# A change to a kernel

A Trainium2 kernel in raw Bass. Each change is traced through the code before it is run; then its result is given, and at the end why.

## The inputs

From the reference program:

~~~python
D_MODEL = 1024
BATCH = 1
SEQ = 1024
DEPTH = 2
GRID_W = 64
CTX_LEN = 256
N_MOD = 6
EPS = 1e-6
ROPE_BASE = 10000.0
QBLK = 128
NEG_INF = -1e30
A_HEADS = 12
A_NOPE = 64
A_ROPE = 32
A_QK = A_NOPE + A_ROPE
A_V = 64
A_Q_LORA = 256
A_KV_LORA = 128
A_IN = A_Q_LORA + A_KV_LORA + A_ROPE
B_GROUPS = 4
B_GDIM = 64
B_WIDTH = B_GROUPS * B_GDIM
EVEN_IN = A_IN + B_WIDTH
EVEN_MIX = A_HEADS * A_V + B_WIDTH
C_HEADS = 12
C_KV_HEADS = 4
C_GROUP = C_HEADS // C_KV_HEADS
C_HDIM = 64
C_WINDOW = 128
C_QW = C_HEADS * C_HDIM
C_KW = C_KV_HEADS * C_HDIM
D_GROUPS = 4
D_GDIM = 64
D_WIDTH = D_GROUPS * D_GDIM
D_WINDOWS = (2, 4, 8, 16)
ODD_IN = C_QW + 2 * C_KW + D_WIDTH
ODD_MIX = C_QW + D_WIDTH
D_FF = 2816
CONV_W = 3
N_EVEN = (DEPTH + 1) // 2
N_ODD = DEPTH // 2
kernel_name = 'hybrid_mla_fnet_swa_pool_dit'
_drawn_inputs = setup_inputs
def setup_inputs(seed: int = 0) -> dict:
    key = jax.random.key(seed)
    ks = iter(jax.random.split(key, 32))
    D = D_MODEL
    def nrm(shape, scale):
        return jax.random.normal(next(ks), shape, jnp.float32) * scale
    def gain(shape):
        return 1.0 + nrm(shape, 0.02)
    return {
        'x': nrm((BATCH, SEQ, D), 1.0),
        'c': nrm((BATCH, D), 1.0),
        'ctx': nrm((BATCH, CTX_LEN, D), 1.0),
        'c_ctx': nrm((D,), 1.0),
        'mod_w': nrm((DEPTH, D, N_MOD * D), 0.5 * D ** -0.5),
        'mod_b': nrm((DEPTH, N_MOD * D), 0.01),
        'norm1_g': gain((DEPTH, D)),
        'norm2_g': gain((DEPTH, D)),
        'mla_w_in': nrm((N_EVEN, D, EVEN_IN), D ** -0.5),
        'mla_cq_g': gain((N_EVEN, A_Q_LORA)),
        'mla_ckv_g': gain((N_EVEN, A_KV_LORA)),
        'mla_w_uq': nrm((N_EVEN, A_Q_LORA, A_HEADS * A_QK), A_Q_LORA ** -0.5),
        'mla_w_ukv': nrm((N_EVEN, A_KV_LORA, A_HEADS * (A_NOPE + A_V)), A_KV_LORA ** -0.5),
        'mla_q_g': gain((N_EVEN, A_QK)),
        'mla_k_g': gain((N_EVEN, A_QK)),
        'fnet_w': nrm((N_EVEN, B_GROUPS, B_GDIM, B_GDIM), B_GDIM ** -0.5),
        'even_w_out': nrm((N_EVEN, EVEN_MIX, D), EVEN_MIX ** -0.5),
        'win_w_in': nrm((N_ODD, D, ODD_IN), D ** -0.5),
        'win_q_g': gain((N_ODD, C_HDIM)),
        'win_k_g': gain((N_ODD, C_HDIM)),
        'win_sink': nrm((N_ODD, C_KV_HEADS, C_GROUP), 0.5),
        'pool_w': nrm((N_ODD, D_GROUPS, D_GDIM, D_GDIM), D_GDIM ** -0.5),
        'pool_scale': 0.5 + nrm((N_ODD, D_WIDTH), 0.1),
        'odd_w_out': nrm((N_ODD, ODD_MIX, D), ODD_MIX ** -0.5),
        'ffn_up': nrm((DEPTH, D, 2 * D_FF), D ** -0.5),
        'ffn_conv_w': nrm((DEPTH, CONV_W, 2 * D_FF), CONV_W ** -0.5),
        'ffn_conv_b': nrm((DEPTH, 2 * D_FF), 0.01),
        'ffn_down': nrm((DEPTH, D_FF, D), D_FF ** -0.5),
    }
def setup_inputs(seed=0):
    import zlib
    import numpy as np
    out = dict(_drawn_inputs(seed))
    spreads = {}
    factors = {'ctx': 3.727,
     'mod_b': 4.363,
     'norm1_g': 8.0,
     'norm2_g': 6.51,
     'mla_cq_g': 8.0,
     'mla_ckv_g': 8.0,
     'mla_q_g': 8.0,
     'mla_k_g': 8.0,
     'win_q_g': 8.0,
     'win_k_g': 8.0,
     'win_sink': 8.0,
     'pool_scale': 4.642,
     'ffn_conv_b': 8.0}
    for name, (base, spread) in spreads.items():
        noise = np.random.default_rng([zlib.crc32(name.encode()), seed]).standard_normal(out[name].shape)
        drawn = base * np.exp(spread * noise) if base else spread * noise
        out[name] = __import__('jax').numpy.asarray(drawn.astype(out[name].dtype))
    for name, factor in factors.items():
        out[name] = (out[name] * factor).astype(out[name].dtype)
    return out
~~~

## The kernel

This version passes the check below. Parts that the changes do not touch are left out, as marked.

~~~python
from contextlib import ExitStack, contextmanager
from itertools import count
import numpy as np
import concourse.bass as bass
from concourse import mybir
F32 = mybir.dt.float32
BF16 = mybir.dt.bfloat16
F32R = mybir.dt.float32r
ALU = mybir.AluOpType
ACT = mybir.ActivationFunctionType
AX_X = mybir.AxisListType.X
ds = bass.ds
P = 128
D = 1024
KT = D // P
SEQ, CTX = 1024, 256
T = SEQ + CTX
GRID_W = 64
# ... lines 19 to 21 left out
BANK = 512
CH = [(0, 512), (512, 1024), (1024, 1280)]
STREAMS = [(0, SEQ, 0), (SEQ, T, 1)]
A_HEADS, A_NOPE, A_ROPE, A_V = 12, 64, 32, 64
A_QK = A_NOPE + A_ROPE
A_SCALE = A_QK ** -0.5
C_HEADS, C_KV, C_HD = 12, 4, 64
C_GROUP = C_HEADS // C_KV
# ... lines 30 to 33 left out
C_IDENT, C_ONES, C_BONES, C_R0, C_R1, C_SEL, C_GE, C_LE, C_COSC, C_SINC = [i * P for i in range(10)]
N_CONST = 10 * P
# ... lines 36 to 38 left out
def constants():
# ... lines 40 to 60 left out
    def rope(dim):
        n = dim // 4
        inv = np.float32(10000.0) ** (-np.arange(n, dtype=np.float32) / np.float32(n))
        row, col = (t // GRID_W).astype(np.float32), (t % GRID_W).astype(np.float32)
# ... lines 65 to 84 left out
    half = np.array([1, 2, 4, 8])
# ... lines 86 to 89 left out
def program(nc, a, out):
    ctx = ExitStack()
    with ctx:
        def sb(name, shape, dt=F32):
            return ctx.enter_context(nc.sbuf_tensor(name, shape, dt))
        held = []
        def sem(name):
            held.append(nc.alloc_semaphore(name))
# ... lines 98 to 102 left out
        X = sb("X", [P, KT, T])
        cst = sb("cst", [P, N_CONST])
# ... lines 105 to 112 left out
        PS = ctx.enter_context(nc.psum_tensor("PS", [P, 8 * BANK], F32))
# ... lines 114 to 116 left out
        O_ACC = ARENA - T
        O_SQ = ARENA - 4 * T
# ... lines 119 to 125 left out
        def ps(bank, n, rows=slice(0, P)):
            return PS[rows, bank * BANK:bank * BANK + n]
        ident = cst[:, C_IDENT:C_IDENT + P]
        ones = cst[:, C_ONES:C_ONES + P]
# ... lines 130 to 132 left out
        def mods():
            NC = DEPTH * N_MOD * D // BANK
            with ExitStack() as c2:
                def tensor(name, shape, dt=F32):
                    return c2.enter_context(nc.sbuf_tensor("mod_" + name, shape, dt))
# ... lines 138 to 140 left out
                row = tensor("row", [4, 2, BANK])
                W = [tensor(f"w{b}", [P, KT, BANK]) for b in range(4)]
# ... lines 143 to 149 left out
                def at_least(eng, name, value):
                    if not (isinstance(value, int) and value <= 0):
                        eng.wait_ge(s[name], value)
# ... lines 153 to 167 left out
                def _(sp):
# ... lines 169 to 171 left out
                    def load(i, j):
                        at_least(sp, "low", 4 * i + j - 3)
                        sp.dma_start(W[j][:, :, :], a["mod_w"][ds(4 * i + j, 1)].rearrange("o p k n -> (o p) k n"))\
                            .then_inc(s[f"w{j}"], 16)
# ... lines 176 to 183 left out
                def _(act):
# ... lines 185 to 188 left out
                    def high(i, j):
# ... lines 190 to 219 left out
                def _(dve):
# ... lines 221 to 234 left out
                    def low(i, j):
# ... lines 236 to 238 left out
                    def add(i, j):
                        dve.wait_ge(s["cols"], 4 * i + j + 1)
                        dve.tensor_tensor(mod[:, ds(16 * i + 4 * j, 4), :],
                                          ps(4 + j % 2, 8).rearrange("p (x y) -> p x y", y=2),
                                          modb[:, ds(16 * i + 4 * j, 4), :], ALU.add).then_inc(s["out"], 1)
# ... lines 244 to 251 left out
        def split_norm(tag, layer, which, n, uh, ul, lnb, tt1):
            chunks = [c for c in CH if c[0] < n]
            streams = [x for x in STREAMS if x[0] < n]
            s = {n_: nc.alloc_semaphore(tag + n_) for n_ in ("sq", "sum", "acc", "ln", "rinv", "t", "uh", "ul")}
            acc = big(O_ACC, T)
            sq = [big(O_SQ + b * T, T) for b in range(2)]
            tt = [acc, tt1]
            class parts:
# ... lines 260 to 286 left out
                def add(dve, k):
                    dve.wait_ge(s["sq"], k + 1)
                    if k >= 2:
                        dve.wait_ge(s["sum"], k - 1)
                    dve.tensor_tensor(acc[:, :n], acc[:, :n], sq[k % 2][:, :n], ALU.add).then_inc(s["sum"], 1)
                def dve_apply(dve):
# ... lines 293 to 300 left out
                    for k in range(KT):
                        if k >= 2:
                            dve.wait_ge(s["ul"], k - 1)
                        for lo, hi, v in streams:
                            g = gsc[:, (2 * layer + which) * KT + k, v:v + 1]
                            op = dve.scalar_tensor_tensor(out=tt[k % 2][:, lo:hi], in0=X[:, k, lo:hi], scalar=g,
                                                          in1=lnb[:, lo:hi], op0=ALU.mult, op1=ALU.mult)
                        op.then_inc(s["t"], 1)
                        if k:
# ... lines 310 to 316 stand in the diff
                if after or n == 0:
                    yield range(n)
                else:
                    with eng.Fori(0, n) as i:
                        yield [i]
            W = [big(woff + b * D, KT, P) for b in range(2)]
            Wh = [place(tag + f"wh{b}", woff + (2 + b) * D, KT, P) for b in range(2)]
# ... lines 324 to 338 stand in the diff
                        act.wait_ge(s[f"w{b}"], 16 * i + 16)
                        act.wait_ge(s[f"mm{b}"], i)
                        act.activation(Wh[b][:, :, :], W[b], ACT.Copy).then_inc(s[f"high{b}"], 1)
                    if norm and norm.first:
                        for k in range(KT):
                            norm.square(act, k)
                    high(0, 0)
                    if norm:
                        norm.act_apply(act)
                    if source is not None:
                        for k in range(KT):
                            act.activation(rh[:, k, :], source[:, k, :], ACT.Copy).then_inc(s["srch"], 1)
                    def square(m):
                        if after and m >= 0:
                            act.wait_ge(s[f"taken{m % 2}"], m // 2 + 1)
# ... lines 354 to 382 left out
                def _(dve):
                    def low(b, i):
                        dve.wait_ge(s[f"high{b}"], i + 1)
                        dve.tensor_tensor(Wl[b][:, :, :], W[b], Wh[b][:, :, :].bitcast(F32), ALU.subtract)\
                            .then_inc(s[f"low{b}"], 1)
                    def store(b, i):
                        dve.wait_ge(s[f"mm{b}"], i + 1)
                        take(dve, 2 * i + b, PS[:, 3 * b * BANK:3 * b * BANK + tokens[b]])\
                            .then_inc(s[f"taken{b}"], 1)
                    if norm and norm.first:
                        for k in range(1, KT):
                            norm.add(dve, k)
                    low(0, 0)
                    if norm:
                        norm.dve_apply(dve)
                    if source is not None:
                        for k in range(KT):
# ... lines 400 to 405 stand in the diff
                    with each(dve, tiles // 2 - 1) as trips:
                        for i in trips:
                            low(1, i)
                            store(0, i)
                            add(2 * i - 1 if after else -1)
                            low(0, i + 1)
                            store(1, i)
                            add(2 * i if after else -1)
# ... lines 414 to 420 left out
            def take(dve, m, y):
                for lo, hi, v in [x for x in STREAMS if x[0] < tokens]:
                    xs = X[:, ds(m, 1), lo:hi].rearrange("p o n -> p (o n)")
                    op = dve.scalar_tensor_tensor(out=xs, in0=y[:, lo:hi], scalar=moda(layer, which, m, v), in1=xs,
                                                  op0=ALU.mult, op1=ALU.add)
                return op
# ... lines 427 to 431 left out
        def ffn(layer, n, norm, after=None):
# ... lines 433 to 436 left out
            with ExitStack() as c2:
# ... lines 438 to 446 left out
                W = [buf(KT, P) for b in range(2)]
# ... lines 448 to 464 left out
                def at_least(eng, name, value):
                    if not (isinstance(value, int) and value <= 0):
                        eng.wait_ge(s[name], value)
# ... lines 468 to 476 left out
                def _(sp):
                    def load(g, place):
                        t_, kind = PLACES[place % 4]
                        g = g + place // 4
                        at_least(sp, "lo", 4 * g + place % 4 - 1)
                        sp.dma_start(W[place % 2][:, :, :], a["w_up"][layer][ds(kind * FT + 2 * g + t_, 1)]
                                     .rearrange("o p (k n) -> (o p) k n", k=KT)).then_inc(s[f"w{place % 2}"], 16)
# ... lines 484 to 533 left out
                def _(act):
                    def high(g, place):
# ... lines 536 to 540 left out
                    def centre(g, place):
# ... lines 542 to 546 left out
                        act.activation((cg, cv)[kind][:, :], psv(UPB[kind]), ACT.Identity,
                                       scale=cw[:, ds(f, 1), 1], bias=cw[:, ds(f, 1), 3]).then_inc(s["cen"], 1)
# ... lines 549 to 585 left out
                def _(dve):
                    def low(g, place):
# ... lines 588 to 621 left out
                    def add(g, after=None):
                        at_least(dve, "acc", NO * g)
                        for r, (m, c) in enumerate(outs):
                            lo, hi = chunks[c]
                            dve.wait_ge(s["y"], NO * g + r + 1)
                            dve.scalar_tensor_tensor(out=X[:, m, lo:hi], in0=ps(DNB[r % 2], hi - lo),
                                                     scalar=moda(layer, 5, m, 0 if lo < SEQ else 1), in1=X[:, m, lo:hi],
                                                     op0=ALU.mult, op1=ALU.add).then_inc(s["acc"], 1)
                            if after and c == len(chunks) - 1 and m >= 2:
                                after.add(dve, m - 1)
                        if after:
                            after.add(dve, KT - 1)
# ... lines 634 to 653 left out
        O_MIX = KT * T
        O_H = O_MIX + KT * T
        O_A = O_H + 6 * T
        U = big(0, KT, T)
        MIX = big(O_MIX, KT, T)
        H = big(O_H, 6, T)
        def copy_take(dst, tokens):
# ... lines 661 to 667 stand in the diff
            o = O_A
            def take(*shape):
                nonlocal o
                v = big(o, *shape)
                o += int(np.prod(shape))
                return v
            sq = take(2, T)
# ... lines 675 to 684 left out
            ALT = take(HALF)
            DC = take(2, 2, CTX)
            assert o <= O_MIX + 6 * T
            COS, SIN, NYQ = slice(0, HALF), slice(HALF, 2 * HALF), slice(2 * HALF, 2 * HALF + 1)
# ... lines 689 to 695 stand in the diff
                def _(sp):
                    sp.dma_start(DF, a["dft"]).then_inc(s["df"], 16)
                    sp.dma_start(ALT[0:1, :], a["alt"]).then_inc(s["df"], 16)
                    sp.dma_start(wv, a["w_v0"]).then_inc(s["w"], 16)
                    sp.dma_start(DC, a["dftc"].rearrange("t p s n -> p t s n")).then_inc(s["dc"], 16)
# ... lines 701 to 707 stand in the diff
                    n = 0
                    for i, (tiles, width, _) in enumerate(parts):
                        for t_ in tiles:
                            if n >= 2:
                                act.wait_ge(s["acc"], n - 1)
                            act.activation(sq[:, n % 2, :], H[:, t_, :], ACT.Square).then_inc(s["sq"], 1)
                            n += 1
                        act.wait_ge(s["acc"], n)
                        if i:
                            act.wait_ge(s["rinv"], 1)
                        act.activation(lnb, PS[:, 3 * i * BANK:3 * i * BANK + T], ACT.Ln, bias=eps[:, 0:1],
                                       scale=1.0 / width).then_inc(s["ln"], 1)
                        act.wait_ge(s["ln"], i + 1)
                        act.activation(PS[:, 3 * i * BANK:3 * i * BANK + T], lnb, ACT.Exp, scale=-0.5)\
                            .then_inc(s["rinv"], 1)
# ... lines 723 to 804 left out
                def _(dve):
                    for p in range(2):
                        h = H[:, 4 + p, :]
                        dve.tensor_copy(E[:, p, 0:1], h[:, 0:1]).then_inc(s["eo"], 1)
# ... lines 809 to 812 left out
                    dve.tensor_copy(FW, ps(6, 4 * P).rearrange("p (x y) -> p x y", x=2)).then_inc(s["fwc"], 1)
# ... lines 814 to 838 left out
                    dve.tensor_copy(MIX[:, 6:8, HALF], ps(5, 2)).then_inc(s["yc"], 1)
                    dve.wait_ge(s["y"], 3)
                    dve.tensor_copy(MIX[:, 6:8, SEQ:T], ps(4, 2 * CTX).rearrange("p (x y) -> p x y", x=2))\
                        .then_inc(s["yc"], 1)
        def heads0():
            o = O_A
            def take(*shape):
                nonlocal o
                v = big(o, *shape)
                o += int(np.prod(shape))
# ... lines 849 to 857 stand in the diff
            sk = take(T)
            t1 = take(BANK)
# ... lines 860 to 893 stand in the diff
                    def load(p, b):
                        sp.dma_start(wq[b], a["wqk0"][ds(p, 1)].rearrange("o p n -> (o p) n")).then_inc(s[f"w{b}"], 16)
                    load(0, 0)
                    load(1, 1)
                    with sp.Fori(0, 5) as i:
                        sp.wait_ge(s["raw"], 12 * i + 6)
                        load(2 * i + 2, 0)
                        sp.wait_ge(s["raw"], 12 * i + 12)
                        load(2 * i + 3, 1)
                @block.gpsimd
                def _(pool):
                    pool.memset(sk[0:64, :], 0.0).then_inc(s["zero"], 1)
                    pool.wait_ge(s["zero"], 1)
# ... lines 907 to 950 stand in the diff
                        if w == 0:
                            pe.wait_ge(s[f"w{b}"], 16 * use + 16)
                            at_least(pe, "fin", p - 1)
                        at_least(pe, "sq", 6 * p + w)
                        if w < 3:
                            mm = pe.matmul(ps(RB, hi - lo, slice(0, 64)), wq[b][:, 192:256], H[:, 2, lo:hi],
# ... lines 957 to 962 left out
                    def squares(p, w):
                        lo, hi = CH[w % 3]
                        pe.wait_ge(s["sq"], 6 * p + w + 1)
                        at_least(pe, "out", 6 * p + w)
                        src = sk[0:A_QK, lo:hi] if w < 3 else sq[w % 2][0:A_QK, :hi - lo]
# ... lines 968 to 973 left out
                    def step(kind, n, p, b, use):
# ... lines 975 to 986 left out
                        if kind == "max" and n == 8:
                            for c in range(2):
                                pe.wait_ge(s["mc"], NM * p + 3 * n + c - 2)
                                pe.matmul(ps(RB + c, CTX), qb[0:A_QK, SEQ + c * P:SEQ + (c + 1) * P],
                                          kb[0:A_QK, SEQ:T], start=True, stop=True).then_inc(s["mx"], 1)
                        if kind == "row":
                            pe.wait_ge(s["mn"], p + 1)
                            for n in range(10):
                                mm = pe.matmul(ps(RB + n // 4, BANK, slice(96, 97))[:, (n % 4) * P:(n % 4 + 1) * P],
                                               mcb[:, n:n + 1], identb[:, :], start=True, stop=True)
                            mm.then_inc(s["mrow"], 1)
                    def head(h, b, use, prep, before):
                        for u in range(NU):
                            if u + 1 < NU:
                                qk(h, b, u + 1)
# ... lines 1002 to 1011 stand in the diff
                        pe.wait_ge(s["kr"], 1)
                        pe.wait_ge(s["zero"], 1)
                        mm = pe.matmul(ps(RB + c, hi - lo, slice(0, A_QK)), rot0[:, 1, :], sk[0:A_QK, lo:hi],
                                       start=True, stop=True)
                    mm.then_inc(s["krm"], 1)
# ... lines 1017 to 1030 stand in the diff
                        lo, hi = CH[w % 3]
                        n = hi - lo
                        act.wait_ge(s["raw"], 6 * p + w + 1)
                        if w < 3:
                            at_least(act, "out", 6 * p)
                            act.activation(kx[0:64, lo:hi], ps(RB, n, slice(0, 64)), ACT.Copy,
                                           scale=sml[0:64, W_G0 + 1:W_G0 + 2]).then_inc(s["rawc"], 1)
                            act.activation(sk[0:64, lo:hi], ps(RB, n, slice(0, 64)), ACT.Square).then_inc(s["sq"], 1)
# ... lines 1039 to 1048 left out
                    def inverse(p, w):
# ... lines 1050 to 1053 left out
                        act.activation(lnb[0:96, :n], ps(NB, n, slice(0, 96)), ACT.Ln, bias=eps[0:96, 0:1],
                                       scale=1.0 / A_QK).then_inc(s["ln"], 1)
                        act.wait_ge(s["ln"], 6 * p + w + 1)
                        act.activation(ps(NB, n, slice(0, 96)), lnb[0:96, :n], ACT.Exp, scale=-0.5)\
                            .then_inc(s["rinv"], 1)
                    def step(kind, n, p, b):
                        if kind == "prep":
                            if n < 6:
                                project(p, n)
                            if n:
                                inverse(p, n - 1)
                        if kind == "row":
# ... lines 1066 to 1099 stand in the diff
                    act.wait_ge(s["krt"], 1)
# ... lines 1101 to 1108 stand in the diff
                        head(2 * i + 2, 0, True, True)
                    head(LAST, 1, False, True)
                    inverse_sum(LAST)
                @block.vector
# ... lines 1113 to 1121 stand in the diff
                        g = sml[0:96, W_G0:W_G0 + 1]
                        norm_ = ps(NB, n, slice(0, 96))
                        if w < 3:
                            dve.wait_ge(s["rinv"], 6 * p + w + 1)
                            dve.tensor_tensor(ka[b][0:96, lo:hi], kx[0:96, lo:hi], norm_, ALU.mult)\
# ... lines 1127 to 1129 left out
                        if w == 5:
                            dve.wait_ge(s["rinv"], 6 * p + w + 1)
                            dve.scalar_tensor_tensor(out=qa[b][0:96, lo:hi], in0=x, scalar=g, in1=norm_,
                                                     op0=ALU.mult, op1=ALU.mult).then_inc(s["out"], 1)
                            return
                        v = 2 * p + w - 3
                        dve.wait_ge(s["sq"], 6 * p + w + 1)
# ... lines 1137 to 1148 left out
                    def step(kind, n, p, b):
                        if kind == "prep" and n:
                            unit(p, b, n - 1)
                        if kind == "max":
                            for c, (lo, hi) in enumerate(CH if n < 8 else CH[2:] * 2):
                                r = 3 * n + c
                                dve.wait_ge(s["mx"], NM * p + r + 1)
                                if r == 0:
                                    at_least(dve, "mn", p)
                                dve.reduce_max(mc[:, r:r + 1], ps(RB + c, hi - lo), AX_X).then_inc(s["mc"], 1)
                        if kind == "row":
                            dve.wait_ge(s["mc"], NM * p + NM)
                            at_least(dve, "mrow", p)
                            dve.tensor_reduce(mcb[:, 0:8], mc[:, 0:24].rearrange("p (x y) -> p x y", y=3), AX_X,
                                              ALU.max, negate=True)
                            dve.tensor_scalar(mcb[:, 8:10], mc[:, 24:26], -1.0, None, ALU.mult).then_inc(s["mn"], 1)
                    dve.wait_ge(s["tab"], 16)
                    dve.wait_ge(s["kr"], 1)
                    dve.scalar_tensor_tensor(out=kx[64:96, :], in0=sk[64:96, :], scalar=sml[64:96, W_G0 + 1:W_G0 + 2],
                                             in1=rope[64:96, 0, :], op0=ALU.mult, op1=ALU.mult).then_inc(s["krt"], 1)
                    dve.wait_ge(s["krm"], 1)
                    T_ = PS[64:96, RB * BANK:RB * BANK + T]
                    dve.tensor_tensor(T_, T_, rope[64:96, 1, :], ALU.mult).then_inc(s["krp"], 1)
                    dve.wait_ge(s["krt"], 1)
# ... lines 1173 to 1189 stand in the diff
        linear("in0_", a["w_in0"], halves, 6, (T, T), O_A + 2 * T, copy_take(H, T),
               norm=split_norm("n0_", 0, 0, T, *halves, big(O_A, T), big(O_A + T, T)))
        latents_and_fourier()
        heads0()
        recycle()
# ... lines 1195 to 1201 stand in the diff
        PAD = 8
        ZW = SEQ + 2 * PAD
        O_B = O_Z + 2 * ZW
        u1h, u1l = place("u1h", 0, KT, T), place("u1l", KT * T, KT, T)
        norm10 = split_norm("n1_", 1, 0, T, u1h, u1l, big(O_QK1, T), big(O_QK1 + T, T))
        ffn(0, T, norm0, after=norm10)
# ... lines 1208 to 1290 left out
        def heads1():
            free = [[KT * SEQ, O_QK1], [O_Z, ARENA]]
            def take(*shape):
                n = int(np.prod(shape))
                part = next(f for f in free if f[1] - f[0] >= n)
                part[0] += n
                return big(part[0] - n, *shape)
            qa = [[take(SEQ) for _ in range(C_GROUP)] for _ in range(2)]
            ka = [take(T) for _ in range(2)]
            pr = [take(BANK) for _ in range(2)]
            sq = [take(BANK) for _ in range(2)]
# ... lines 1302 to 1304 left out
            qb = [take(SEQ // 2).bitcast(BF16) for _ in range(C_GROUP)]
            kb = take(T // 2).bitcast(BF16)
# ... lines 1307 to 1310 left out
            lnr = take(SEQ)
            SB, TB, RB, NB = 4, 5, 6, 7
            WIN = [(max(t - 1, 0), min(t + 2, 8)) for t in range(8)]
            units = [(8, 0, 4), (8, 4, 8), (9, 0, 4), (9, 4, 8)] + [(t, *WIN[t]) for t in range(8)]
            NU = len(units)
# ... lines 1316 to 1330 left out
            with ExitStack() as c2:
# ... lines 1332 to 1336 left out
                def at_least(eng, name, value):
                    if value > 0:
                        eng.wait_ge(s[name], value)
# ... lines 1340 to 1379 left out
                def _(pe):
                    spreads = 0
                    def qk(g, j, u):
                        kt, q0, q1 = units[u]
# ... lines 1384 to 1396 left out
                    def pv(g, j, u):
                        kt, q0, q1 = units[u]
# ... lines 1399 to 1409 left out
                    def spread(idx, G):
                        nonlocal spreads
                        at_least(pe, "out", NW * G + min(max(idx - 1, 0), NW))
                        at_least(pe, "mr", C_GROUP * G + rows_before(idx))
                        pe.wait_ge(s["o"], 2 * spreads + 2)
                        pe.wait_ge(s["es"], spreads + 1)
                        for c in range(2):
                            mm = pe.matmul(ps(SB + c, BANK, slice(0, 64)), cst[0:97, C_SEL:C_SEL + 64],
                                           o97[0:97, c * BANK:(c + 1) * BANK], start=True, stop=True)
                        mm.then_inc(s["bc"], 1)
                        spreads += 1
                    def step(n, G):
# ... lines 1422 to 1470 left out
                def _(act):
                    def step(n, G):
                        if n < NW:
                            lo, hi = CH[prods[n][1]]
                            m = hi - lo
                            at_least(act, "nt", NW * G + n - 1)
                            act.activation(sq[n % 2][:, :m], QK1[:, 2 * G + prods[n][0], lo:hi], ACT.Square)\
                                .then_inc(s["sq"], 1)
                        if 0 < n < NW + 1:
                            w = n - 1
                            lo, hi = CH[prods[w][1]]
                            m = hi - lo
                            act.wait_ge(s["nt"], NW * G + w + 1)
                            at_least(act, "rinv", NW * G + w)
                            act.activation(lnb[:, :m], ps(NB, m), ACT.Ln, bias=eps[:, 0:1], scale=1.0 / C_HD)\
                                .then_inc(s["ln"], 1)
                            act.wait_ge(s["ln"], NW * G + w + 1)
                            act.activation(ps(NB, m), lnb[:, :m], ACT.Exp, scale=-0.5).then_inc(s["rinv"], 1)
                        kind, j, _ = order[n]
                        if kind == "row":
                            act.wait_ge(s["mrow"], C_GROUP * G + j + 1)
                            act.activation(qa[G % 2][j][64:65, :], PS[64:65, SB * BANK:SB * BANK + SEQ], ACT.Copy)\
                                .then_inc(s["mr"], 1)
# ... lines 1494 to 1499 left out
                        act.activation(pr[u % 2][:, :n], ps(u % 2, n), ACT.Exp, scale=C_SCALE).then_inc(s["P"], 1)
# ... lines 1501 to 1527 left out
                def _(dve):
                    heads = 0
                    def finish():
# ... lines 1531 to 1534 left out
                        half = 64 * (h % 2)
                        dve.tensor_tensor(MIX1[half:half + 64, h // 2, :], o97[0:64, :],
                                          PS[0:64, SB * BANK:SB * BANK + SEQ], ALU.mult).then_inc(s["fin"], 1)
                    def step(n, G):
# ... lines 1539 to 1591 left out
        linear("pool_", a["w_pool"], (u1h, u1l), 2, (SEQ, SEQ), O_B, pool_take,
               norm=norm10)
# ... lines 1594 to 1617 left out
    def tiles(m, width=P):
# ... lines 1619 to 1679 left out
~~~

## The check

Each version is built for the chip and then run in the instruction-level simulator with its race detector on. The run must end, and the outputs must be finite and agree with the reference within bounds. A version can fail by a data race, a semaphore race, a deadlock, NaN or inf, wrong values, a read of memory that it has not written, or a refusal by the build. The simulator fills memory that was never written with NaN and refuses most reads of bytes that still belong to an earlier tile. The race detector takes semaphore waits and drains, with what follows from them, as order. Queue order serves between TensorE's matmuls and transposes, except in the row-tile case below; on another engine it does not order a compute instruction's write after an earlier compute instruction's read, whatever the distance. It also counts as data races, when nothing orders them, two engines on one PSUM bank and 32-partition quadrant, reads included; two matmuls from different row tiles of one tiling mode into one bank and quadrant; and two Pool instructions in which different Q7 cores both read or both write the same 16 partitions, the cores being counted from each operand's start partition. A wait on an engine's compute instruction covers its earlier compute instructions. Most reads of SBUF or PSUM bytes last written under another tensor's name are refused, padding included.

## Change 1, to the kernel above

~~~diff
--- before.py
+++ after.py
@@ -310,7 +310,7 @@
                             rest(k - 1)
                     rest(KT - 1)
             return parts
-        def linear(tag, w, rhs, tiles, tokens, woff, take, source=None, norm=None, after=None):
+        def linear(tag, w, rhs, tiles, tokens, woff, take, source=None, norm=None, after=None, reload=False):
             rh, rl = rhs
             @contextmanager
             def each(eng, n):
@@ -324,15 +324,22 @@
             Wl = [place(tag + f"wl{b}", woff + (4 + b) * D, KT, P) for b in range(2)]
             with ExitStack() as c2:
                 s = {n: sem(tag + n) for n in
-                     ("srch", "srcl") + tuple(f"{n}{b}" for n in ("w", "high", "low", "mm", "taken") for b in range(2))}
+                     ("srch", "srcl", "x") + tuple(f"{n}{b}" for n in ("w", "high", "low", "mm", "taken") for b in range(2))}
                 block = c2.enter_context(nc.Block())
                 @block.sync
                 def _(sp):
-                    with sp.Fori(0, tiles // 2) as i:
-                        for b in range(2):
-                            sp.wait_ge(s[f"low{b}"], i)
-                            sp.dma_start(W[b], w[ds(2 * i + b, 1)].rearrange("o p (k n) -> (o p) k n", k=KT))\
-                                .then_inc(s[f"w{b}"], 16)
+                    def load(i, b):
+                        sp.dma_start(W[b], w[ds(2 * i + b, 1)].rearrange("o p (k n) -> (o p) k n", k=KT))\
+                            .then_inc(s[f"w{b}"], 16)
+                    load(0, 0)
+                    load(0, 1)
+                    if reload:
+                        sp.dma_start(X[:, :, :], a["xT"]).then_inc(s["x"], 16)
+                    if tiles > 2:
+                        with sp.Fori(1, tiles // 2) as i:
+                            for b in range(2):
+                                sp.wait_ge(s[f"low{b}"], i)
+                                load(i, b)
                 @block.scalar
                 def _(act):
                     def high(b, i):
@@ -400,6 +407,8 @@
                             dve.wait_ge(s["srch"], k + 1)
                             dve.tensor_tensor(rl[:, k, :], source[:, k, :], rh[:, k, :].bitcast(F32), ALU.subtract)\
                                 .then_inc(s["srcl"], 1)
+                    if reload:
+                        dve.wait_ge(s["x"], 16)
                     def add(m):
                         if after and m >= 1:
                             after.add(dve, m)
@@ -661,7 +670,7 @@
             def take(dve, m, y):
                 return dve.tensor_copy(dst[:, ds(m, 1), :tokens].rearrange("p o n -> p (o n)"), y)
             return take
-        V0 = U[:, :, :].rearrange("p k n -> p (k n)")[:, 0:10 * A_HEADS * 65]\
+        V0 = U[:, :, :].rearrange("p k n -> p (k n)")[:, 0:10 * A_HEADS * 64]\
             .rearrange("p (t h d) -> p t h d", t=10, h=A_HEADS)
         def latents_and_fourier():
             HALF = SEQ // 2
@@ -689,7 +698,7 @@
             parts = [((0, 1), 256, W_CQG), ((2,), 128, W_CKVG)]
             with ExitStack() as c2:
                 s = {n: sem("lf_" + n) for n in
-                     ("w", "df", "dc", "sq", "acc", "ln", "rinv", "u", "v", "vc", "one", "zero", "eo", "fw", "fwc",
+                     ("w", "df", "dc", "sq", "acc", "ln", "rinv", "u", "v", "vc", "zero", "eo", "fw", "fwc",
                       "ab", "abc", "y", "sbc", "yc")}
                 block = c2.enter_context(nc.Block())
                 @block.sync
@@ -701,7 +710,6 @@
                 @block.gpsimd
                 def _(pool):
                     pool.memset(O[:, :, 0:1], 0.0).then_inc(s["zero"], 1)
-                    pool.memset(V0[:, :, :, 64], 1.0).then_inc(s["one"], 1)
                 @block.scalar
                 def _(act):
                     act.preload_act_table_set("natural_log_exp_and_others")
@@ -849,9 +857,11 @@
                 return v
             qa = [take(T) for _ in range(2)]
             ka = [take(T) for _ in range(2)]
-            vs = [take(10, 65) for _ in range(2)]
+            vs = [take(10, 64) for _ in range(2)]
             wq = [take(256) for _ in range(2)]
-            pr = [take(BANK) for _ in range(2)]
+            Xf = X[:, :, :].rearrange("p k n -> p (k n)")
+            acc = [Xf[:, n * T:(n + 1) * T] for n in range(2)]
+            pr = [Xf[:, 2 * T + n * 2 * BANK:2 * T + (n + 1) * 2 * BANK] for n in range(3)]
             raw = [take(BANK) for _ in range(2)]
             sq = [take(BANK) for _ in range(2)]
             kx = take(T)
@@ -860,34 +870,40 @@
             lnb = take(BANK)
             mc = take(26)
             mcb = take(6).bitcast(BF16)
-            o65 = take(T)
+            osb = take(BANK + P)
             rope = H[:, 4:6, :]
             lnr = H[:, 3, :]
             Uf = U[:, :, :].rearrange("p k n -> p (k n)")
             qb = Uf[:, 7800:7800 + T // 2].bitcast(BF16)
             kb = Uf[:, 7800 + T // 2:7800 + T].bitcast(BF16)
-            NU = 22
-            units = [(kt, c) for kt in range(10) for c in (0, 1)] + [(8, 2), (9, 2)]
+            NU = 11
+            NA = NU - 1
             NM = 26
             LAST = A_HEADS - 1
-            RB, NB, TB = 5, 6, 7
+            OB, RB, NB, TB = 4, 5, 6, 7
             with ExitStack() as c2:
                 s = {n: sem("h0_" + n) for n in
                      ("tab", "w0", "w1", "one", "zero", "kr", "krc", "krt", "krm", "krp", "krs", "S", "P", "PV", "raw", "rawc",
                       "sq", "nt", "ln", "rinv", "t1", "ts", "ta", "out", "cast", "vs", "mx", "mc", "mn", "mrow",
-                      "mr", "o", "bc", "lnr", "rs", "fin")}
+                      "mr", "o", "bc", "lnr", "rs", "fin", "ad")}
                 block = c2.enter_context(nc.Block())
                 def at_least(eng, name, value):
                     if not (isinstance(value, int) and value <= 0):
                         eng.wait_ge(s[name], value)
-                def step_of(u):
-                    if 3 <= u <= 9:
-                        return "prep", u - 3
-                    if 10 <= u <= 18:
-                        return "max", u - 10
-                    if u == 19:
-                        return "row", 0
-                    return None, 0
+                def steps_of(u):
+                    found = []
+                    for v in (2 * u, 2 * u + 1):
+                        if 4 <= v <= 10:
+                            found.append(("prep", v - 4))
+                        if 11 <= v <= 18:
+                            found.append(("max", v - 11))
+                        if v == 18:
+                            found.append(("max", 8))
+                        if v == 19:
+                            found.append(("row", 0))
+                    return found
+                def before_buffer(h, u):
+                    return (h, u - 3) if u >= 3 else (h - 1, (9, 10, 8)[u])
                 @block.sync
                 def _(sp):
                     sp.dma_start(rope[0:A_QK], a["rope0"]).then_inc(s["tab"], 16)
@@ -907,44 +923,84 @@
                     for b in range(2):
                         pool.memset(ka[b][96:97, :], 1.0).then_inc(s["one"], 1)
                     pool.wait_ge(s["one"], 2)
-                    for p in range(A_HEADS):
-                        b = p % 2
-                        at_least(pool, "cast", 6 * p)
+                    def values(p):
                         at_least(pool, "PV", NU * (p - 1))
-                        pool.tensor_copy(vs[b], V0[:, :, p, :]).then_inc(s["vs"], 1)
-                        at_least(pool, "mx", NM * p)
-                        for w in range(6):
-                            lo, hi = CH[w % 3]
-                            src, dst = (ka[b], kb) if w < 3 else (qa[b], qb)
-                            pool.wait_ge(s["out"], 6 * p + w + 1)
-                            if w == 0:
-                                pool.wait_ge(s["vs"], p + 1)
-                            pool.tensor_copy(dst[0:A_QK, lo:hi], src[0:A_QK, lo:hi]).then_inc(s["cast"], 1)
+                        pool.tensor_copy(vs[p % 2], V0[:, :, p, :]).then_inc(s["vs"], 1)
+                    def cast(p, w):
+                        lo, hi = CH[w % 3]
+                        src, dst = (ka[p % 2], kb) if w < 3 else (qa[p % 2], qb)
+                        if w == 0:
+                            at_least(pool, "mx", NM * p)
+                        pool.wait_ge(s["out"], 6 * p + w + 1)
+                        pool.tensor_copy(dst[0:A_QK, lo:hi], src[0:A_QK, lo:hi]).then_inc(s["cast"], 1)
+                    def add(h, u):
+                        ac, p = acc[h % 2], pr[u % 3]
+                        pool.wait_ge(s["P"], NU * h + u + 1)
+                        if u == 1:
+                            at_least(pool, "bc", h - 1)
+                            op = pool.tensor_tensor(ac[:, 0:SEQ], pr[0][:, :], p[:, :], ALU.add)
+                        elif u < 10:
+                            pool.wait_ge(s["ad"], NA * h + u - 1)
+                            op = pool.tensor_tensor(ac[:, 0:SEQ], ac[:, 0:SEQ], p[:, :], ALU.add)
+                        else:
+                            op = pool.tensor_tensor(ac[:, SEQ:T], p[:, 0:CTX], p[:, CTX:2 * CTX], ALU.add)
+                        op.then_inc(s["ad"], 1)
+                    values(0)
+                    for w in range(6):
+                        cast(0, w)
+                    for h in range(A_HEADS):
+                        for u in range(1, NU):
+                            if h < LAST and u == 2:
+                                values(h + 1)
+                            if h < LAST:
+                                for w in {3: (0,), 4: (1, 2), 5: (3, 4, 5)}.get(u, ()):
+                                    cast(h + 1, w)
+                            add(h, u)
                 @block.tensor
                 def _(pe):
                     def qk(h, b, u):
-                        kt, c = units[u]
-                        lo, hi = CH[c]
+                        sb_ = 2 * ((b + u) % 2)
                         at_least(pe, "P", NU * h + u - 1)
                         if u == 0:
                             pe.wait_ge(s["mr"], h + 1)
-                        pe.matmul(ps(u % 2, hi - lo), ka[b][0:97, kt * P:(kt + 1) * P], qa[b][0:97, lo:hi],
-                                  start=True, stop=True).then_inc(s["S"], 1)
+                        if u == 1:
+                            at_least(pe, "o", 2 * h)
+                        for n in range(2):
+                            if u < 10:
+                                mm = pe.matmul(ps(sb_ + n, BANK), ka[b][0:97, u * P:(u + 1) * P],
+                                               qa[b][0:97, n * BANK:(n + 1) * BANK], start=True, stop=True)
+                            else:
+                                mm = pe.matmul(ps(sb_, BANK)[:, n * CTX:(n + 1) * CTX],
+                                               ka[b][0:97, (8 + n) * P:(9 + n) * P], qa[b][0:97, SEQ:T],
+                                               start=True, stop=True)
+                        mm.then_inc(s["S"], 1)
                     def pv(h, b, u):
-                        kt, c = units[u]
-                        lo, hi = CH[c]
+                        sb_ = 2 * ((b + u) % 2)
                         pe.wait_ge(s["P"], NU * h + u + 1)
                         if u == 0:
                             pe.wait_ge(s["vs"], h + 1)
-                        if u in (0, 1, 20):
-                            at_least(pe, "o", 3 * h - 2 + c)
-                        pe.matmul(ps(2 + c, hi - lo, slice(0, 65)), vs[b][:, kt, :], pr[u % 2][:, :hi - lo],
-                                  start=(kt == (8 if c == 2 else 0)), stop=(kt == 9)).then_inc(s["PV"], 1)
-                    def spread(h):
-                        pe.wait_ge(s["o"], 3 * h + 3)
-                        for n, (lo, hi) in enumerate(CH):
-                            mm = pe.matmul(ps(RB + n, hi - lo, slice(0, 64)), cst[0:65, C_SEL:C_SEL + 64],
-                                           o65[0:65, lo:hi], start=True, stop=True)
+                            at_least(pe, "o", 2 * h)
+                        p = pr[u % 3]
+                        if u < 10:
+                            for c in range(2):
+                                mm = pe.matmul(ps(OB, BANK, slice(64 * c, 64 * c + 64)), vs[b][:, u, :],
+                                               p[:, c * BANK:(c + 1) * BANK], start=(u == 0), stop=(u == 9))
+                        else:
+                            for t_ in range(2):
+                                for c in range(2):
+                                    mm = pe.matmul(ps(sb_ + 1, P, slice(64 * c, 64 * c + 64)), vs[b][:, 8 + t_, :],
+                                                   p[:, t_ * CTX + c * P:t_ * CTX + (c + 1) * P],
+                                                   start=(t_ == 0), stop=(t_ == 1))
+                        mm.then_inc(s["PV"], 1)
+                    def spread(h, b):
+                        pe.wait_ge(s["ad"], NA * h + NA)
+                        ac = acc[b]
+                        for c in range(2):
+                            pe.matmul(ps(RB, BANK, slice(64 * c, 64 * c + 64)), ones[:, 0:64],
+                                      ac[:, c * BANK:(c + 1) * BANK], start=True, stop=True)
+                        for c in range(2):
+                            mm = pe.matmul(ps(NB, P, slice(64 * c, 64 * c + 64)), ones[:, 0:64],
+                                           ac[:, SEQ + c * P:SEQ + (c + 1) * P], start=True, stop=True)
                         mm.then_inc(s["bc"], 1)
                     def project(p, b, use, w):
                         lo, hi = CH[w % 3]
@@ -1002,10 +1058,13 @@
                             elif prep:
                                 qk(h + 1, 1 - b, 0)
                             if u == 1 and before:
-                                spread(h - 1)
-                            if prep:
-                                step(*step_of(u), h + 1, 1 - b, use)
+                                spread(h - 1, 1 - b)
+                            steps = steps_of(u) if prep else []
+                            for one in steps[:1]:
+                                step(*one, h + 1, 1 - b, use)
                             pv(h, b, u)
+                            for one in steps[1:]:
+                                step(*one, h + 1, 1 - b, use)
                     pe.wait_ge(s["tab"], 16)
                     pe.wait_ge(s["one"], 2)
                     for c, (lo, hi) in enumerate(CH):
@@ -1017,14 +1076,16 @@
                     pe.wait_ge(s["krc"], 1)
                     pe.wait_ge(s["krs"], 1)
                     for u in range(NU):
-                        step(*step_of(u), 0, 0, 0)
+                        for one in steps_of(u):
+                            step(*one, 0, 0, 0)
                     qk(0, 0, 0)
                     head(0, 0, 0, True, False)
                     with pe.Fori(0, 5) as i:
                         head(2 * i + 1, 1, i + 1, True, True)
                         head(2 * i + 2, 0, i + 1, True, True)
                     head(LAST, 1, 0, False, True)
-                    spread(LAST)
+                    pe.wait_ge(s["fin"], LAST)
+                    spread(LAST, 1)
                 @block.scalar
                 def _(act):
                     def project(p, w):
@@ -1066,34 +1127,37 @@
                             act.wait_ge(s["mrow"], p + 1)
                             act.activation(qa[b][96:97, :], PS[96:97, RB * BANK:RB * BANK + T], ACT.Copy)\
                                 .then_inc(s["mr"], 1)
-                    def exps(h, u):
-                        lo, hi = CH[units[u][1]]
+                    def exps(h, b, u):
+                        sb_ = 2 * ((b + u) % 2)
                         act.wait_ge(s["S"], NU * h + u + 1)
-                        at_least(act, "PV", NU * h + u - 1)
-                        act.activation(pr[u % 2][:, :hi - lo], ps(u % 2, hi - lo), ACT.Exp, scale=A_SCALE)\
+                        hb, ub = before_buffer(h, u)
+                        at_least(act, "PV", NU * hb + ub + 1)
+                        at_least(act, "ad", NA * hb + max(ub, 1))
+                        w = 2 * BANK if u < 10 else BANK
+                        act.activation(pr[u % 3][:, 0:w], PS[:, sb_ * BANK:sb_ * BANK + w], ACT.Exp, scale=A_SCALE)\
                             .then_inc(s["P"], 1)
                     def inverse_sum(h):
                         act.wait_ge(s["bc"], h + 1)
                         at_least(act, "rs", h)
-                        r = PS[0:64, RB * BANK:RB * BANK + T]
-                        act.activation(lnr[0:64, :], r, ACT.Ln).then_inc(s["lnr"], 1)
+                        r = PS[:, RB * BANK:RB * BANK + BANK + P]
+                        act.activation(lnr[:, 0:BANK + P], r, ACT.Ln).then_inc(s["lnr"], 1)
                         act.wait_ge(s["lnr"], h + 1)
-                        act.activation(r, lnr[0:64, :], ACT.Exp, scale=-1.0).then_inc(s["rs"], 1)
+                        act.activation(r, lnr[:, 0:BANK + P], ACT.Exp, scale=-1.0).then_inc(s["rs"], 1)
                     def head(h, b, prep, before):
                         for u in range(NU):
                             if u + 1 < NU:
-                                exps(h, u + 1)
+                                exps(h, b, u + 1)
                             elif prep:
-                                exps(h + 1, 0)
+                                exps(h + 1, 1 - b, 0)
                             if u == 1 and before:
                                 inverse_sum(h - 1)
                             if prep:
-                                step(*step_of(u), h + 1, 1 - b)
+                                for one in steps_of(u):
+                                    step(*one, h + 1, 1 - b)
                         act.wait_ge(s["PV"], NU * h + NU)
                         at_least(act, "fin", h)
-                        for c, (lo, hi) in enumerate(CH):
-                            act.activation(o65[0:65, lo:hi], ps(2 + c, hi - lo, slice(0, 65)), ACT.Copy)\
-                                .then_inc(s["o"], 1)
+                        act.activation(osb[:, 0:BANK], ps(OB, BANK), ACT.Copy).then_inc(s["o"], 1)
+                        act.activation(osb[:, BANK:BANK + P], ps(2 * b + 1, P), ACT.Copy).then_inc(s["o"], 1)
                     act.wait_ge(s["zero"], 1)
                     act.activation(sk[64:96, :], H[0:32, 3, :], ACT.Copy).then_inc(s["kr"], 1)
                     act.wait_ge(s["krm"], 1)
@@ -1101,8 +1165,9 @@
                     act.activation(sk[64:96, :], H[0:32, 3, :], ACT.Square).then_inc(s["krs"], 1)
                     act.wait_ge(s["krs"], 1)
                     for u in range(NU):
-                        step(*step_of(u), 0, 0)
-                    exps(0, 0)
+                        for one in steps_of(u):
+                            step(*one, 0, 0)
+                    exps(0, 0, 0)
                     head(0, 0, True, False)
                     with act.Fori(0, 5) as i:
                         head(2 * i + 1, 1, True, True)
@@ -1113,9 +1178,12 @@
                 def _(dve):
                     def finish(h, tile, half):
                         dve.wait_ge(s["rs"], h + 1)
-                        dve.tensor_tensor(MIX[64 * half:64 * half + 64, ds(tile, 1), :].rearrange("p o n -> p (o n)"),
-                                          o65[0:64, :], PS[0:64, RB * BANK:RB * BANK + T], ALU.mult)\
-                            .then_inc(s["fin"], 1)
+                        for n, (lo, w) in enumerate(((0, BANK), (BANK, BANK), (SEQ, P), (SEQ + P, P))):
+                            rows_, at = slice(64 * (n % 2), 64 * (n % 2) + 64), BANK * (n // 2)
+                            op = dve.tensor_tensor(
+                                MIX[64 * half:64 * half + 64, ds(tile, 1), lo:lo + w].rearrange("p o n -> p (o n)"),
+                                osb[rows_, at:at + w], PS[rows_, RB * BANK + at:RB * BANK + at + w], ALU.mult)
+                        op.then_inc(s["fin"], 1)
                     def unit(p, b, w):
                         lo, hi = CH[w % 3]
                         n = hi - lo
@@ -1173,17 +1241,17 @@
                     dve.wait_ge(s["krp"], 1)
                     dve.tensor_tensor(kx[64:96, :], kx[64:96, :], T_, ALU.add).then_inc(s["krc"], 1)
                     dve.wait_ge(s["krc"], 1)
-                    for u in range(NU):
-                        step(*step_of(u), 0, 0)
-                    for u in range(NU):
-                        step(*step_of(u), 1, 1)
+                    def steps(p, b):
+                        for u in range(NU):
+                            for one in steps_of(u):
+                                step(*one, p, b)
+                    steps(0, 0)
+                    steps(1, 1)
                     with dve.Fori(0, 5) as i:
                         finish(2 * i, i, 0)
-                        for u in range(NU):
-                            step(*step_of(u), 2 * i + 2, 0)
+                        steps(2 * i + 2, 0)
                         finish(2 * i + 1, i, 1)
-                        for u in range(NU):
-                            step(*step_of(u), 2 * i + 3, 1)
+                        steps(2 * i + 3, 1)
                     finish(10, 5, 0)
                     finish(LAST, 5, 1)
         halves = place("u0h", 0, KT, T), place("u0l", O_MIX, KT, T)
@@ -1195,7 +1263,7 @@
         halves = place("mix0h", 0, KT, T), place("mix0l", O_H, KT, T)
         norm0 = ffn_norm(0, T)
         linear("out0_", a["w_out0"], halves, KT, (T, T), O_H + KT * T, residual(0, 2, T), source=MIX,
-               after=norm0)
+               after=norm0, reload=True)
         O_QK1 = 2 * KT * T
         O_V1 = O_QK1 + KT * T
         O_Z = O_V1 + 10 * C_KV * 65
~~~

### Trace

1. The diff, hunk by hunk.
- `linear` gains `reload` and semaphore `x`. The sync loads are peeled: trip 0 stands before `Fori(1, tiles // 2)`, and an optional DMA fills `X` from `a["xT"]`. DVE waits on `x`.
- `V0` goes from 65 to 64 columns per head. The ones memset and its semaphore `one` leave the Fourier block.
- In `heads0`, `vs` is 64 wide, `acc` and three `pr` buffers move into `X`, and `osb` replaces `o65`.
- Units go from 22 to 11. `steps_of`, `before_buffer` and semaphore `ad` are new.
- Pool adds the probabilities. The copies and casts are reordered.
- PE scores use bank pairs 0/1 and 2/3, outputs use bank 4 and an odd score bank, and sums use banks 5 and 6.
- ACT `exps`, `inverse_sum` and the `osb` copies change. DVE `finish` becomes four ops.
- `out0_` is called with `reload=True`.

2. Linear loads. With 6 tiles, loads (0,0) and (0,1) are followed by trips 1 and 2, each waiting for `low{b}` >= i. Trip 1 needs low 1, so `W[b]` is no longer read. With 8 tiles the last trip is 3. With 2 tiles the loop is skipped. `w{b}` still reaches 16*i+16 with only one DMA in flight per semaphore. Closed.

3. Is `X` free as scratch, and does it come back? Between `in0_` and `out0_`, the printed writers fill H, U and MIX. `residual`, the first to change X, runs in `out0_`, so the original input is the right content. `acc` covers elements 0 to 2560 and `pr` covers 2560 to 5632 of 10240. The reload covers all of X, and its semaphore reaches 16 once. DVE waits for it before any `take`; ACT's `square` waits for `taken`, which follows. The old readers belong to an earlier block. The layout of `a["xT"]` and the first load of X are in lines left out.

4. Do V0 and the bf16 buffers collide? V0 is 10*12*64 = 7680 elements, and `qb` begins at 7800. They are disjoint. The writer of V0 is left out. Arena use in `heads0` falls: `vs` loses 20, `pr` leaves, and `osb` is 640 against 1280.

5. Probability buffers. Units 0..10 use buffers 0,1,2,0,1,2,0,1,2,0,1. For the next head, units 0,1,2 follow units 9,10,8, as `(9, 10, 8)[u]` says. `exps(h,3)` waits for PV >= 11h+1 and ad >= 10h+1; add 1 reads both unit 0 and unit 1. `exps(h,10)` waits for unit 7: PV 11h+8, ad 10h+7. `exps(h+1,1)` waits for PV 11h+11 and ad 10h+10. Both readers are covered.

6. Accumulators. Add 1 of head h writes `acc[h%2]` after bc >= h-1, and `spread(h-2)` brings bc to h-1. Adds 2 to 9 each wait for ad >= 10h+u-1, covering the same-engine read after write that Pool needs. Add 10 writes the separate columns SEQ:T. `spread` waits for 10h+10. All these Pool operands start at partition 0, so each Q7 core keeps its own partitions.

7. Score banks. Head 0: unit 0 in 0/1, unit 1 in 2/3, unit 10 in 0/1. Head 1: unit 0 in 2/3, unit 10 in 2/3. The pair alternates across the head edge. `qk(u)` waits for P >= 11h+u-1, which is unit u-2. Context output for unit 10 goes to bank 1 (b=0) or bank 3 (b=1), matching `ps(2 * b + 1, P)`. Could `qk(h+1,1)` overwrite it early? It waits for o >= 2(h+1), which is both copies of head h. `pv(h+1,0)` has the same wait for bank 4. Closed.

8. Written bits. In bank 4 the halves are partitions 0-63 and 64-127, each with `start=(u == 0)`. The Trainium skill's PSUM page limits a first matmul's clearing to the quadrants written, so the halves do not disturb one another. Unit 10's interleaved groups also lie in different quadrants. The two score matmuls of unit 10 share a bank, but neither accumulates, and clearing bits leaves data. These new matmuls use all 128 contraction rows, or 97 for scores, so there is no second row tile.

9. Banks 5 and 6. `spread(h-1)` comes at u=1 of head h, after `qk(h,0)` waited for `mr` h+1, which follows every maximum and every normalisation of head h. The next projection is at u=2 and waits for `fin` >= p-1 = h, reached by `finish(h-1)`. For the last, `fin` >= 11 is `finish(10)`. ACT orders Ln and Exp by `lnr`; DVE waits for `rs`. No overlap remains.

10. Schedule. `steps_of`: u=2 prep 0,1; u=3 prep 2,3; u=4 prep 4,5; u=5 prep 6, max 0; u=6 to 8 max 1 to 6; u=9 max 7, max 8, row. Every step appears once, in order. Can the Pool casts block `exps`? Cast 0 precedes add 3 and needs out 0, produced at u=2. Add 3 is first needed by `exps(h,6)`, issued at u=5. Casts 3,4,5 precede add 5 and need prep 6 at u=5; add 5 is first needed by `exps(h,8)` at u=7. At u=5 PE runs prep 6 before `pv(h,5)` and max 0. Its P(h,5) was issued by ACT at u=4. No cycle.

11. Values. `values(h+1)` waits for PV >= 11h, the end of head h-1 on that slot, and PE waits for vs h+2. Overwriting `ka[b]` and `qa[b]` two heads later is held by the projection's `fin` wait, which follows every read of head p-2. `kb` and `qb` are held by mx >= 26p.

12. Results. `finish` maps n=0..3 to query columns 0, 512, 1024, 1152, with rows 0/64 and offsets 0/512. PV writes exactly that layout, and `spread` gives sums in the same rows. The context slices `t_ * CTX + c * P` agree with the score layout. Each DVE op has one PSUM and one SBUF input starting at the same partition. `osb` is rewritten only after fin >= h. `lnr` now uses 128 rows of H tile 3; its key-rope rows were consumed before head 0, and each Ln write precedes its read. Semaphores grow by only one or two per group.

13. No step leads to a failure. The riskiest new access is the context output sharing a score bank; `if u == 1: at_least(pe, "o", 2 * h)` closes it. X as scratch is closed by the reload and DVE's wait on `x`. The unprinted layout of `xT` is the remaining doubt. The forecast is a pass.

Verdict before the run: it passes the check (chance of passing: 87 in 100).

### Result

The version passed the check. It also gave the right result on a Trainium2 chip.

## Why change 1 passed

A near version failed with a data race:

~~~text
PsumBankConflict: PSUM bank conflict (core 0): PE WRITE(PS) and the earlier DVE READ(PS) both use PSUM bank 5, partitions 0-31, and nothing orders them: the earlier instruction is DVE instruction #659 and engine PE is only synchronized with DVE instructions through #658.
Prior Instruction I-4051 : DVE TensorTensor wait:S[h0_rs]>=11 out=[dt.float32@part1_690_set+6400:[[10240, 64], [1, 512]]] in=[dt.float32@part40_1386_set:[[640, 64], [1, 512]], dt.float32@PS_set+2560:[[4096, 64], [1, 512]]] op=AluOpType.mult 
[cut]
~~~

From that version to this one:

~~~diff
--- before.py
+++ after.py
@@ -1085,4 +1085,5 @@
                         head(2 * i + 2, 0, i + 1, True, True)
                     head(LAST, 1, 0, False, True)
+                    pe.wait_ge(s["fin"], LAST)
                     spread(LAST, 1)
                 @block.scalar
~~~

The easiest place to break is the last `spread(LAST, 1)`. It overwrites banks 5 and 6, where DVE reads the inverse sums of head 10.

Earlier heads need no wait of their own. Before `spread(h - 1)` in head h, PE has run `project` for p = h one head earlier. That call's `at_least(pe, "fin", p - 1)` covers `finish(h - 2)`. For `spread(10)` this is `fin` >= 10, from the projection for head 11.

`spread(LAST, 1)` would need `fin` >= 11. `head(LAST, 1, 0, False, True)` prepares nothing, so no projection supplies it. The wait inside `spread`, `ad` >= 120, covers Pool's adds and not DVE's `finish(10, 5, 0)`. ACT's own `fin` wait before the `osb` copies is not passed on to PE at this point.

The near version lacks `pe.wait_ge(s["fin"], LAST)`. Its message fits: DVE #659 waits for `h0_rs` >= 11, writes at +6400 = 5 * 1280 (MIX tile 5), and reads PS at +2560 = 5 * 512 (bank 5). That is the first op of `finish(10, 5, 0)`, and PE is synchronized only through #658. The PE instruction is not printed, but it is likely the first matmul of `spread(LAST, 1)`. The added wait asks for 11 increments, and the increment of `finish(10, 5, 0)` is the eleventh.

The deciding rule, stated by the checker and the PSUM page, is that two engines must not be unordered on one bank and quadrant.

The trace in hindsight. The forecast was right. Step 9 decided it: "For the last, `fin` >= 11 is `finish(10)`" names exactly the wait that the near version lacked. Step 13 ranks the context output in a score bank as riskiest, while the near version broke at the last `spread`; the reasoning still covers both.

Step 12 is loose where it says "Semaphores grow by only one or two per group": `linear` gains one (`x`), `heads0` gains one (`ad`), and the Fourier block loses one (`one`).

Step 3 left open the layout of `a["xT"]` and the first load of X, and step 4 the writer of V0; those lines are left out. The simulator pass and the correct chip result settle that these fit for the tested inputs.

To carry over. When matmul results in PSUM are reused per head and the order against the reader comes from the next head's preparation, check the last head, which prepares nothing: it needs its own wait for the previous head's reader.
